# A change to a kernel

A Trainium2 kernel in Tile. Each change is traced through the code before it is run; then its result is given, and at the end why.

## The reference

~~~python
import jax, jax.numpy as jnp
from jax import lax
import numpy as np
D_MODEL = 1024
BATCH = 1
SEQ = 512
DEPTH = 1
GRID_W = 64
EPS = 1e-6
NEG_INF = -1e30
NA_HEADS = 8
NA_HEAD_DIM = 64
NA_WIN_H = 8
NA_WIN_W = 16
NA_QBLOCK_W = 16
NA_BAND_W = NA_QBLOCK_W + NA_WIN_W
NA_WIDTH = NA_HEADS * NA_HEAD_DIM
MLA_HEADS = 8
MLA_QK_NOPE = 64
MLA_QK_ROPE = 32
MLA_V_DIM = 64
MLA_Q_LORA = 256
MLA_KV_LORA = 128
MLA_QBLOCK = 128
MLA_WIDTH = MLA_HEADS * MLA_V_DIM
ROPE_THETA = 10000.0
MIX_WIDTH = NA_WIDTH + MLA_WIDTH
D_IN = 3 * NA_WIDTH + MLA_Q_LORA + MLA_KV_LORA + MLA_QK_ROPE
D_FF = 2816
kernel_name = "hybrid_na_mla_macaron_block"
def rms_norm(x, g):
    xf = x.astype(jnp.float32)
    y = xf * lax.rsqrt(jnp.mean(xf * xf, axis=-1, keepdims=True) + EPS)
    return (y * g.astype(jnp.float32)).astype(x.dtype)
def swiglu(h, w_gu, w_down):
    gate, up = jnp.split(h @ w_gu, 2, axis=-1)
    return (jax.nn.silu(gate) * up) @ w_down
def grid_rope_tables(seq):
    t = jnp.arange(seq)
    row = (t // GRID_W).astype(jnp.float32)
    col = (t % GRID_W).astype(jnp.float32)
    n_freq = MLA_QK_ROPE // 4
    inv_freq = 1.0 / (ROPE_THETA ** (jnp.arange(n_freq, dtype=jnp.float32) / n_freq))
    ang = jnp.concatenate([row[:, None] * inv_freq[None, :], col[:, None] * inv_freq[None, :]], axis=-1)
    return jnp.cos(ang), jnp.sin(ang)
def apply_rope(x, cos, sin):
    xf = x.astype(jnp.float32)
    x1, x2 = jnp.split(xf, 2, axis=-1)
    return jnp.concatenate([x1 * cos - x2 * sin, x2 * cos + x1 * sin], axis=-1).astype(x.dtype)
def neighbourhood_attention(q, k, v, rpb):
    B, S, H, D = q.shape
    R = S // GRID_W
    KH = min(NA_WIN_H, R)
    NCB = GRID_W // NA_QBLOCK_W
    rows = jnp.arange(R)
    row_start = jnp.clip(rows - KH // 2, 0, R - KH)
    key_rows = row_start[:, None] + jnp.arange(KH)
    c0 = jnp.arange(NCB) * NA_QBLOCK_W
    band_start = jnp.clip(c0 - NA_WIN_W // 2, 0, GRID_W - NA_BAND_W)
    key_cols = band_start[:, None] + jnp.arange(NA_BAND_W)
    q_cols = c0[:, None] + jnp.arange(NA_QBLOCK_W)
    win_start = jnp.clip(q_cols - NA_WIN_W // 2, 0, GRID_W - NA_WIN_W)
    kc = key_cols[:, None, :]
    col_mask = (kc >= win_start[..., None]) & (kc < win_start[..., None] + NA_WIN_W)
    row_off = key_rows - rows[:, None] + (NA_WIN_H - 1)
    col_off = jnp.clip(kc - q_cols[:, :, None] + (NA_WIN_W - 1), 0, 2 * NA_WIN_W - 2)
    bias = rpb.astype(jnp.float32)[:, row_off[:, None, None, :, None], col_off[None, :, :, None, :]]
    bias = bias.transpose(1, 2, 0, 3, 4, 5)
    bias = jnp.where(col_mask[:, None, :, None, :], bias, NEG_INF)
    qg = q.reshape(B, R, NCB, NA_QBLOCK_W, H, D)
    ridx = key_rows[:, None, :, None]
    cidx = key_cols[None, :, None, :]
    kg = k.reshape(B, R, GRID_W, H, D)[:, ridx, cidx]
    vg = v.reshape(B, R, GRID_W, H, D)[:, ridx, cidx]
    s = jnp.einsum('brnqhd,brnijhd->brnhqij', qg, kg).astype(jnp.float32) * (D ** -0.5)
    s = s + bias[None]
    sh = s.shape
    p = jax.nn.softmax(s.reshape(sh[:-2] + (sh[-2] * sh[-1],)), axis=-1).reshape(sh)
    o = jnp.einsum('brnhqij,brnijhd->brnqhd', p.astype(v.dtype), vg)
    return o.reshape(B, S, H * D)
def latent_attention(c_q, c_kv, k_rope, q_norm_g, w_uq, kv_norm_g, w_ukv, cos, sin):
    B, S, _ = c_q.shape
    H = MLA_HEADS
    q = (rms_norm(c_q, q_norm_g) @ w_uq).reshape(B, S, H, MLA_QK_NOPE + MLA_QK_ROPE)
    q_nope, q_rot = jnp.split(q, [MLA_QK_NOPE], axis=-1)
    kv = (rms_norm(c_kv, kv_norm_g) @ w_ukv).reshape(B, S, H, MLA_QK_NOPE + MLA_V_DIM)
    k_nope, v = jnp.split(kv, [MLA_QK_NOPE], axis=-1)
    q_rot = apply_rope(q_rot, cos[:, None, :], sin[:, None, :])
    k_rot = apply_rope(k_rope, cos, sin)
    scale = (MLA_QK_NOPE + MLA_QK_ROPE) ** -0.5
    nqb = S // MLA_QBLOCK
    def block(args):
        qn, qr = args
        s = (jnp.einsum('bqhd,bkhd->bhqk', qn, k_nope)
             + jnp.einsum('bqhd,bkd->bhqk', qr, k_rot)).astype(jnp.float32) * scale
        p = jax.nn.softmax(s, axis=-1)
        return jnp.einsum('bhqk,bkhd->bqhd', p.astype(v.dtype), v)
    qn_b = q_nope.reshape(B, nqb, MLA_QBLOCK, H, MLA_QK_NOPE).swapaxes(0, 1)
    qr_b = q_rot.reshape(B, nqb, MLA_QBLOCK, H, MLA_QK_ROPE).swapaxes(0, 1)
    o = lax.map(block, (qn_b, qr_b))
    return o.swapaxes(0, 1).reshape(B, S, H * MLA_V_DIM)
def setup_inputs(seed: int = 0) -> dict:
    key = jax.random.key(seed)
    ks = iter(jax.random.split(key, 32))
    def w(shape, fan_in):
        return jax.random.normal(next(ks), shape, jnp.float32) * (fan_in ** -0.5)
    def gain(n):
        return 1.0 + 0.05 * jax.random.normal(next(ks), (DEPTH, n), jnp.float32)
    L = DEPTH
    return {
        "x": jax.random.normal(next(ks), (BATCH, SEQ, D_MODEL), jnp.float32),
        "ffn1_pre_g": gain(D_MODEL),
        "ffn1_w_gu": w((L, D_MODEL, 2 * D_FF), D_MODEL),
        "ffn1_w_down": w((L, D_FF, D_MODEL), D_FF),
        "ffn1_post_g": gain(D_MODEL),
        "mix_pre_g": gain(D_MODEL),
        "w_in": w((L, D_MODEL, D_IN), D_MODEL),
        "na_rpb": 0.1 * jax.random.normal(next(ks), (L, NA_HEADS, 2 * NA_WIN_H - 1, 2 * NA_WIN_W - 1), jnp.float32),
        "mla_q_norm_g": gain(MLA_Q_LORA),
        "mla_w_uq": w((L, MLA_Q_LORA, MLA_HEADS * (MLA_QK_NOPE + MLA_QK_ROPE)), MLA_Q_LORA),
        "mla_kv_norm_g": gain(MLA_KV_LORA),
        "mla_w_ukv": w((L, MLA_KV_LORA, MLA_HEADS * (MLA_QK_NOPE + MLA_V_DIM)), MLA_KV_LORA),
        "na_out_norm_g": gain(NA_WIDTH),
        "mla_out_norm_g": gain(MLA_WIDTH),
        "w_out": w((L, MIX_WIDTH, D_MODEL), MIX_WIDTH),
        "mix_post_g": gain(D_MODEL),
        "ffn2_pre_g": gain(D_MODEL),
        "ffn2_w_gu": w((L, D_MODEL, 2 * D_FF), D_MODEL),
        "ffn2_w_down": w((L, D_FF, D_MODEL), D_FF),
        "ffn2_post_g": gain(D_MODEL),
    }
def reference(x, ffn1_pre_g, ffn1_w_gu, ffn1_w_down, ffn1_post_g, mix_pre_g, w_in, na_rpb,
              mla_q_norm_g, mla_w_uq, mla_kv_norm_g, mla_w_ukv, na_out_norm_g, mla_out_norm_g,
              w_out, mix_post_g, ffn2_pre_g, ffn2_w_gu, ffn2_w_down, ffn2_post_g):
    B, S, _ = x.shape
    cos, sin = grid_rope_tables(S)
    split_at = [NA_WIDTH, 2 * NA_WIDTH, 3 * NA_WIDTH,
                3 * NA_WIDTH + MLA_Q_LORA, 3 * NA_WIDTH + MLA_Q_LORA + MLA_KV_LORA]
    h = x
    for l in range(DEPTH):
        f = swiglu(rms_norm(h, ffn1_pre_g[l]), ffn1_w_gu[l], ffn1_w_down[l])
        h = h + 0.5 * rms_norm(f, ffn1_post_g[l])
        z = rms_norm(h, mix_pre_g[l]) @ w_in[l]
        q_na, k_na, v_na, c_q, c_kv, k_rope = jnp.split(z, split_at, axis=-1)
        hs = (B, S, NA_HEADS, NA_HEAD_DIM)
        o_na = neighbourhood_attention(q_na.reshape(hs), k_na.reshape(hs), v_na.reshape(hs), na_rpb[l])
        o_mla = latent_attention(c_q, c_kv, k_rope, mla_q_norm_g[l], mla_w_uq[l],
                                 mla_kv_norm_g[l], mla_w_ukv[l], cos, sin)
        mixed = jnp.concatenate([rms_norm(o_na, na_out_norm_g[l]),
                                 rms_norm(o_mla, mla_out_norm_g[l])], axis=-1) @ w_out[l]
        h = h + rms_norm(mixed, mix_post_g[l])
        f = swiglu(rms_norm(h, ffn2_pre_g[l]), ffn2_w_gu[l], ffn2_w_down[l])
        h = h + 0.5 * rms_norm(f, ffn2_post_g[l])
    return h
_drawn_inputs = setup_inputs
def setup_inputs(seed=0):
    import zlib
    import numpy as np
    out = dict(_drawn_inputs(seed))
    spreads = {}
    factors = {'ffn2_post_g': 3.595}
    for name, (base, spread) in spreads.items():
        noise = np.random.default_rng([zlib.crc32(name.encode()), seed]).standard_normal(out[name].shape)
        drawn = base * np.exp(spread * noise) if base else spread * noise
        out[name] = __import__('jax').numpy.asarray(drawn.astype(out[name].dtype))
    for name, factor in factors.items():
        out[name] = (out[name] * factor).astype(out[name].dtype)
    return out
~~~

## The kernel

This version passes the check below. Parts that the changes do not touch are left out, as marked.

~~~python
import math
from bisect import bisect_left, bisect_right
from contextlib import ExitStack
from heapq import heapify, heappop, heappush
import numpy as np
import concourse.bass as bass
import concourse.tile as tile
from concourse import mybir
from concourse._compat import with_exitstack
F32 = mybir.dt.float32
F32R = mybir.dt.float32r
AF = mybir.ActivationFunctionType
ALU = mybir.AluOpType
AX = mybir.AxisListType
P = 128
D = 1024
S = 512
NT = S // P
KD = D // P
FF = 2816
NFC = FF // P
GW = 64
GR = 8
EPS = 1e-6
NH = 8
TAIL = 4
class Ring:
    def __init__(self, items):
        self.items = items
        self.i = 0
    def get(self):
        r = self.items[self.i % len(self.items)]
        self.i += 1
        return r
class Plan:
    ahead, margin = 250, 0
    TAIL = {"ACT": 95, "DVE": 75, "POOL": 45, "PE": 176}
    LAG = {"ACT": 60, "DVE": 50, "POOL": 85, "PE": 120, "SP": 60}
    def __init__(self, tc):
        self.tc, self.ops, self.maps = tc, [], {}
        nc = tc.nc
        self.engines = {"ACT": nc.scalar, "DVE": nc.vector, "POOL": nc.gpsimd, "PE": nc.tensor, "SP": nc.sync}
    def engine(self, name):
        plan = self
        class Engine:
            def __getattr__(self, op):
                return lambda *a, **k: plan.add(name, op, a, k)
        return Engine()
# ... lines 49 to 103 left out
        kind = lambda x: x.tensor.name.rsplit("_", 1)[0]
        size = math.prod(c for _, c in list(outs[0].ap))
        big = [x for x in ins if math.prod(c for _, c in list(x.ap)[1:]) > 1]
# ... lines 107 to 130 left out
        left, after = self.left[back][:], self.after[back]
# ... lines 132 to 195 left out
    def issue(self, rounds=6):
        n = len(self.ops)
        f = [[] for _ in range(n)]
        b = [list(o[4]) for o in self.ops]
        for j, d in enumerate(b):
            for i in d:
                f[i].append(j)
        self.after = f, b
        self.left = [len(x) for x in b], [len(x) for x in f]
        prio, best = list(range(n)), None
        for r in range(rounds):
            start = self.place(prio, 0)
            if best is None or self.span < best[0]:
                best = self.span, start
            late = self.place([-s for s in start], 1)
# ... lines 211 to 215 left out
def r_(ap):
    return ap.bitcast(F32R)
@with_exitstack
def hybrid_block(ctx, tc, A, out):
    nc = tc.nc
    plan = Plan(tc)
    ACT, DVE, POOL, PE, SP = (plan.engine(e) for e in ("ACT", "DVE", "POOL", "PE", "SP"))
    NCOL, N32 = 53184, 14144
    sb = ctx.enter_context(tc.tile_pool(name="sb", bufs=1))
    pp = ctx.enter_context(tc.tile_pool(name="pp", bufs=1, space=bass.MemoryType.PSUM))
    dp = ctx.enter_context(tc.tile_pool(name="dp", bufs=1, space=bass.MemoryType.DRAM))
    m32 = sb.tile([P, N32], F32, name="m32")
    mem = sb.tile([P, NCOL - N32], F32R, name="memr").bitcast(F32)
    at = [0, 0]
    psum = pp.tile([P, 8 * 512], F32, name="psum")
    h1 = dp.tile([S, D], F32, name="h1")
    h2 = dp.tile([S, D], F32, name="h2")
    gd = [dp.tile([NFC * P, S], F32, name=f"gd{i}") for i in range(2)]
    def bank(i, n=512):
        return psum[:, i * 512 : i * 512 + n]
    def new(n):
        at[0] += n
        assert at[0] <= N32
        return m32[:, at[0] - n : at[0]]
    def newr(n):
        at[1] += n
        assert at[1] <= NCOL - N32
        return mem[:, at[1] - n : at[1]]
    ident = new(P)
    tokt = new(NT * 64).rearrange("p (n c) -> p n c", n=NT)
    gout = new(8)
    ones = new(2)
    ors = [new(8) for _ in range(2)]
    nhalf = new(1)
    zero = new(1)
    stat = Ring([new(8) for _ in range(24)])
    raws = Ring([new(1024) for _ in range(3)])
    his = Ring([newr(1024) for _ in range(4)])
    los = Ring([newr(1024) for _ in range(4)])
    big = new(5248)
    gbuf, scr = big[:, :2048], big[:, 2048:]
    def cut(n, k, o=0):
        return Ring([scr[:, o + i * n : o + (i + 1) * n] for i in range(k)])
    tmps = cut(1024, 3)
    sqr = scr[:, 2688:3200]
    bst = Ring([new(8) for _ in range(8)])
    gbs = Ring([gbuf[:, :1024], gbuf[:, 1024:]])
    hall = new(4096)
    h = [hall[:, n * 1024 : (n + 1) * 1024] for n in range(NT)]
    tbl = h[3][:, 512:]
    mask = h[2][:, 512:768]
    tts = [new(1024)]
    R0 = at[1]
    def reg(o, n):
        assert R0 + o + n <= NCOL - N32
        return mem[:, R0 + o : R0 + o + n]
    xb = [0, 4096]
    def xt(k, t0, t1):
        out = []
        for a in range(2):
            o = a * 2048 + k * 256
            if t1 <= 256 or t0 >= 256:
                out.append(reg(xb[t0 // 256] + o + t0 % 256, t1 - t0))
            else:
                v = reg(xb[0] + o, 256)
                out.append(bass.AP(tensor=v.tensor, offset=v.offset, ap=[v.ap[0], [xb[1] - xb[0], 2], [1, 256]]))
        return out
    DVE.memset(nhalf, -0.5)
    DVE.memset(ones, 1.0)
    DVE.memset(zero, 0.0)
    def load_g(name, n=1024):
        t = gbs.get()
        v = A[name]
        SP.dma_start(t[:, :n], bass.AP(tensor=v.tensor, offset=v.offset, ap=[[0, P], [1, n]]))
        return t
    def split(dst_hi, dst_lo, src, eng=DVE):
        ACT.copy(r_(dst_hi), src)
        eng.tensor_tensor(r_(dst_lo), src, dst_hi, ALU.subtract)
    def fetch(src, n=1024):
        raw = raws.get()[:, :n]
        SP.dma_start(raw, src)
        return raw
    def load_w(src, n=1024, eng=DVE, raw=None, to=None):
        raw = fetch(src, n) if raw is None else raw
        hi, lo = to or (his.get()[:, :n], los.get()[:, :n])
        split(hi, lo, raw, eng)
        return hi, lo
    def mm(ps, a, b, start, stop):
        return PE.matmul(ps, r_(a), r_(b), start=start, stop=stop, skip_group_check=True)
    def mm3(ps, a, b, start, stop):
        mm(ps, a[0], b[0], start, False)
        mm(ps, a[0], b[1], False, False)
        mm(ps, a[1], b[0], False, stop)
    def rstd(ms, st=stat):
        r = st.get()[:, 0:1]
        POOL.tensor_tensor(r, ms, nhalf, ALU.pow)
        return r
    def row_rms(src, scratch, scale, eps, st=stat):
        s = st.get()
        ACT.activation(scratch, src, AF.Square, scale=scale, accum_out=s[:, 0:1])
        DVE.tensor_scalar(s[:, 1:2], s[:, 0:1], eps, None, ALU.add)
        return rstd(s[:, 1:2], st)
    def norm(n, g, t=None, sq=None, st=stat):
        t = tmps.get() if t is None else t
        r = row_rms(h[n], t if sq is None else sq, 1.0 / 32, EPS, st)
        DVE.scalar_tensor_tensor(t, h[n], r, g, ALU.mult, ALU.mult)
        return t
    def put_xT(n, t, banks, raw=None):
        for hf in range(2):
            b = bank(banks[hf])
            for k in range(4):
                kk = hf * 4 + k
                PE.transpose(b[:, k * P : (k + 1) * P], t[:, kk * P : (kk + 1) * P], ident)
            bv = b.rearrange("p (k t) -> p k t", k=4)
            d = [
                reg(xb[n // 2] + a * 2048 + hf * 1024, 1024).rearrange("p (k t) -> p k t", k=4)[
                    :, :, (n % 2) * P : (n % 2 + 1) * P
                ]
                for a in range(2)
            ]
            split(d[0], d[1], bv)
            if raw is not None:
                ACT.copy(raw[:, hf * 512 : hf * 512 + 512], b)
    def ffn(w_gu, w_dn, gpost, on_tile, L, first, resid, mid_tile=None, rs=None):
        direct, steps = L["direct"], L["steps"]
        gdr = gd[0 if rs is not None else 1].rearrange("(c p) t -> c p t", p=P)
        ws = {}
        def load_gu(c):
            for u in range(2):
                i = 2 * c + u
                hi, lo = load_w(w_gu[i], **L["own"].get(i, {}))
                ws[c, u] = (hi.rearrange("p (k j) -> p k j", k=KD), lo.rearrange("p (k j) -> p k j", k=KD))
        def gate_up(cs, spans, nxt):
            pb = {(c, u): bank((4 + 2 * c + u) % 8) for c in cs for u in range(2)}
            for i, (t0, t1) in enumerate(spans):
                for c in cs:
                    order = [(k, u) for u in range(2) for k in range(KD)]
                    for k, u in sorted(order) if c in by_k else order:
                        wh, wl = ws[c, u]
                        mm3(pb[c, u][:, t0:t1], (wh[:, k, :], wl[:, k, :]), xt(k, t0, t1),
                            k == 0 and i == 0, k == KD - 1 and i == len(spans) - 1)
            nxt()
            for c in cs:
                tm = L["tmp"].get()
                sil, g = tm[:, :512], tm[:, 512:]
                if rs is None:
                    ACT.activation(sil, pb[c, 0], AF.Silu)
                else:
                    DVE.tensor_tensor(sil, pb[c, 0], rs, ALU.mult)
                    ACT.activation(sil, sil, AF.Silu)
                    DVE.tensor_tensor(sil, sil, rs, ALU.mult)
                DVE.tensor_tensor(g, pb[c, 1], sil, ALU.mult)
                SP.dma_start(gdr[c], g)
        sums, sets = L["sums"], L["sets"]
        raw4 = []
        outs = [scr[:, 512 * i : 512 * i + 512] for i in range(6)]
        gates, ups = Ring(outs[2:4]), Ring(outs[4:6])
        A_ = {}
        def operands(c):
            m = sets[0 if c == direct else (NFC - 1 - c) % 3]
            sm = sums[L["order"](c)]
            if not raw4:
                o = raws.i % 3
                raw4.append(Ring([raws.items[o], tts[0], raws.items[(o + 1) % 3], raws.items[(o + 2) % 3]]))
            S1, S2, S3, S4 = (sm[:, 512 * i : 512 * i + 512] for i in range(4))
            rg, ru = raw4[0].get(), raw4[0].get()
            SP.dma_start(rg, w_gu[2 * c])
            SP.dma_start(ru, w_gu[2 * c + 1])
            a11, a12, a21, a22 = rg[:, :512], rg[:, 512:], ru[:, :512], ru[:, 512:]
            hi = lambda i, j: m[:, 512 * i : 512 * j]
            lo = lambda i, j: m[:, 3584 + 512 * i : 3584 + 512 * j]
            eng = DVE if c < direct + 2 else POOL
            eng.tensor_tensor(S1, a21, a22, ALU.add)
            split(hi(0, 2), lo(0, 2), rg)
            eng.tensor_tensor(S2, S1, a11, ALU.subtract)
            eng.tensor_tensor(S3, a11, a21, ALU.subtract)
            split(hi(2, 3), lo(2, 3), a22)
            split(hi(3, 5), lo(3, 5), sm[:, 512:1536])
            eng.tensor_tensor(S4, a12, S2, ALU.subtract)
            split(hi(5, 6), lo(5, 6), S1)
            split(hi(6, 7), lo(6, 7), S4)
            A_[c] = [(hi(i, i + 1), lo(i, i + 1)) for i in range(7)]
        def winograd(c):
            b0 = (4 * c) % 8
            al, be, ga, de = (bank(b0 + i) for i in range(4))
            l, r = slice(0, 256), slice(256, 512)
            B = L["B"]
            def prod(ps, i, b):
                ah, al_ = A_[c][i]
                bh, bl = (v.rearrange("p (k t) -> p k t", k=4) for v in B[b])
                for k in range(4):
                    ks = slice(k * P, k * P + P)
                    mm3(ps, (ah[:, ks], al_[:, ks]), (bh[:, k, :], bl[:, k, :]), k == 0, k == 3)
            prod(al[:, l], 0, "11")
            prod(be[:, r], 3, "T2")
            prod(be[:, l], 1, "21")
            prod(ga[:, l], 4, "T3")
            prod(ga[:, r], 5, "T1")
            prod(de[:, l], 2, "T4")
            prod(de[:, r], 6, "22")
            if c + 1 < NFC:
                operands(c + 1)
            p1, u2, u34 = outs[0][:, l], outs[0][:, r], outs[1]
            G, U = gates.get(), ups.get()
            two = lambda x: x.rearrange("p (a t) -> p a t", a=2)
            twice = lambda x: bass.AP(tensor=x.tensor, offset=x.offset, ap=[x.ap[0], [0, 2], [1, 256]])
            pair = lambda x, y: bass.AP(tensor=x.tensor, offset=x.offset, ap=[x.ap[0], [y.offset - x.offset, 2], [1, 256]])
            ACT.copy(p1, al[:, l])
            DVE.tensor_tensor(pair(G[:, l], u2), two(be), twice(p1), ALU.add)
            DVE.tensor_tensor(two(u34), two(ga), twice(u2), ALU.add)
            ACT.activation(G[:, l], G[:, l], AF.Silu)
            DVE.tensor_tensor(ga[:, r], ga[:, r], u34[:, l], ALU.add)
            DVE.tensor_tensor(de, de, u34, ALU.add)
            ACT.activation(G[:, r], de[:, r], AF.Silu)
            swap = lambda x: bass.AP(tensor=x.tensor, offset=x.offset + 256, ap=[x.ap[0], [-256, 2], [1, 256]])
            up = psum[:, (b0 + 2) * 512 + 256 : (b0 + 3) * 512 + 256]
            DVE.tensor_tensor(swap(U), two(up), swap(G), ALU.mult)
            SP.dma_start(gdr[c], U)
        def after(c):
            if 0 < c < direct - 1:
                load_gu(c + 1)
            for f in steps.get(c, ()):
                f()
            if c == direct - 1:
                operands(direct)
        by_k = ()
        if rs is None:
            spans = [(t, t + 256) for t in first]
            load_gu(0)
            load_gu(1)
            gate_up((0, 1), spans, lambda: after(1))
            gate_up((2,), spans, lambda: after(2))
        else:
            ws, by_k = first, (0, 1)
# ... lines 450 to 453 left out
        for c in range(direct, NFC):
            winograd(c)
        if rs is not None:
            ACT.activation(scr[:, 0:1], ups.items[(ups.i - 1) % 2][:, 0:1], AF.Exp)
        plain = [c for c in range(NFC - TAIL) if not any(p <= c < p + 6 for p in L["pairs"])]
        slots = {c: reg(L["slots"][0] + i % 3 * 1024, 1024) for i, c in enumerate(plain)}
        slots |= {c: reg(L["slots"][1] + (c - NFC + TAIL) * 1024, 1024) for c in range(NFC - TAIL, NFC)}
        gT = {}
        at = {(n, hf): 2 * n + hf for n in range(NT) for hf in range(2)}
        def load_gT(c):
            raw = half_g.get()
            SP.dma_start(raw, gdr[c])
            m = slots[c]
            gT[c] = (m[:, :512], m[:, 512:])
            split(m[:, :512], m[:, 512:], raw)
        half_g = Ring([gbuf[:, 1024:1536], gbuf[:, 1536:], tts[0][:, :512], tts[0][:, 512:]])
        def down(c, n, w, first, last, hfs=(0, 1)):
            t = slice(n * P, (n + 1) * P)
            for (a, b) in ((0, 0), (0, 1), (1, 0)):
                for hf in hfs:
                    mm(bank(at[n, hf]), gT[c][a][:, t], w[b][:, hf * 512 : hf * 512 + 512],
                       first and a + b == 0, last and a == 1)
        keep = [hall[:, 512 * i : 512 * i + 512] for i in range(8)]
        raw_w = Ring([scr[:, 1024 * i : 1024 * i + 1024] for i in range(3)])
        def weight_operands(i, c):
            m = reg(L["w_at"][i], 7168)
            r0 = raw_w.get()
            r1 = raws.get() if i == 1 else raw_w.get()
            for r, k in ((r0, c), (r1, c + 1)):
                SP.dma_start(r, w_dn[k * P : (k + 1) * P, :])
            b11, b12, b21, b22 = r0[:, :512], r0[:, 512:], r1[:, :512], r1[:, 512:]
            part = lambda i, j: (m[:, 512 * i : 512 * j], m[:, 3584 + 512 * i : 3584 + 512 * j])
            DVE.tensor_tensor(b12, b12, b11, ALU.subtract)
            split(*part(0, 1), b11)
            split(*part(1, 3), r1)
            DVE.tensor_tensor(b22, b22, b12, ALU.subtract)
            DVE.tensor_tensor(b11, b22, b11, ALU.subtract)
            DVE.tensor_tensor(b21, b21, b22, ALU.subtract)
            split(*part(3, 5), r0)
            split(*part(5, 7), r1)
            return {k: part(i, i + 1) for i, k in enumerate(("11", "21", "22", "T3", "T1", "T4", "T2"))}
        def gate_operands(i, c, n):
            m = [reg(o, 1024) for o in L["g_at"][i]]
            raw = half_g.get()
            for k in range(2):
                SP.dma_start(raw[:, 256 - 256 * k : 512 - 256 * k], gdr[c + k][:, n * P : (n + 2) * P])
            a12, a22, a11, a21 = (raw[:, P * k : P * k + P] for k in range(4))
            part = lambda i, j: (m[0][:, P * i : P * j], m[1][:, P * i : P * j])
            split(*part(0, 3), raw[:, :384])
            POOL.tensor_tensor(a21, a11, a21, ALU.subtract)
            POOL.tensor_tensor(a22, a22, a21, ALU.subtract)
            POOL.tensor_tensor(a12, a12, a22, ALU.subtract)
            POOL.tensor_tensor(a11, a22, a11, ALU.add)
            split(*part(3, 7), raw)
            return {k: part(i, i + 1) for i, k in enumerate(("12", "22", "11", "S4", "S2", "S1", "S3"))}
        def down_pairs(c0):
            x, y = sorted((at[n, 0] // 4, n) for n in (0, 2))
            x, y = x[1], y[1]
            gs = Ring(range(4))
            W = [weight_operands(i, c0 + 2 * i) for i in range(3)]
            for i in range(4):
                ACT.copy(keep[i], bank(4 + i))
            for n in (x, y):
                for i in range(3):
                    G = gate_operands(gs.get(), c0 + 2 * i, n)
                    for b, l, r in ((0, "12", "21"), (1, "S4", "22"), (2, "22", "T4"), (4, "11", "11"),
                                    (5, "S2", "T2"), (6, "S3", "T3"), (7, "S1", "T1")):
                        mm3(bank(b), G[l], W[i][r], b > 3 and i == 0, i == 2)
                to = [keep[6], keep[0], keep[1], keep[2]] if n == x else [bank(i) for i in range(4)]
                p1, u2, u3, u4, u5 = (keep[i] for i in (4, 5, 7, 4, 5))
                back = (lambda i: ACT.copy(bank(i), keep[i])) if n == x else lambda i: None
                add = lambda o, a, b: DVE.tensor_tensor(o, a, b, ALU.add)
                ACT.copy(p1, bank(4))
                add(u2, bank(5), p1)
                add(to[0], bank(0), p1)
                back(0)
                add(u3, bank(6), u2)
                add(u4, bank(7), u2)
                add(to[1], bank(1), u4)
                back(1)
                add(u5, bank(7), u3)
                add(to[2], bank(2), u3)
                back(2)
                add(to[3], bank(3), u5)
                back(3)
            for i, k in enumerate((6, 0, 1, 2)):
                ACT.copy(bank(4 + i), keep[k])
            for i in range(4):
                at[y + i // 2, i % 2], at[x + i // 2, i % 2] = i, 4 + i
        g = load_g(gpost)
        w01 = []
        for c in range(2):
            w01.append(load_w(w_dn[c * P : (c + 1) * P, :]))
            load_gT(c)
        for ns in ((0, 1), (2, 3)):
            for c in range(2):
                for n in ns:
                    down(c, n, w01[c], c == 0, False)
        c = 2
        while c < NFC - TAIL:
            if c in L["pairs"]:
                down_pairs(c)
                c += 6
                continue
            w = load_w(w_dn[c * P : (c + 1) * P, :])
            load_gT(c)
            for n in range(NT):
                down(c, n, w, c == 0, False)
            c += 1
        for n in range(NT):
            SP.dma_start(h[n], resid(n))
        ws = []
        for c in range(NFC - TAIL, NFC):
            ws.append(load_w(w_dn[c * P : (c + 1) * P, :]))
            load_gT(c)
        ts, sqs = cut(1024, 2), cut(512, 2, 2048)
        for n in range(NT):
            s = stat.get()
            t = ts.get()
            for hf in range(2):
                c = slice(hf * 512, hf * 512 + 512)
                for i, k in enumerate(range(NFC - TAIL, NFC)):
                    down(k, n, ws[i], False, i == TAIL - 1, (hf,))
                if hf == 0 and mid_tile:
                    mid_tile(n)
                f = bank(2 * n + hf)
                ACT.activation(sqs.get(), f, AF.Square, scale=1.0 / 16, accum_out=s[:, hf : hf + 1])
                if hf:
                    DVE.tensor_scalar(s[:, 2:3], s[:, 0:1], s[:, 1:2], 4 * EPS, ALU.add, ALU.add)
                DVE.tensor_tensor(t[:, c], f, g[:, c], ALU.mult)
            r = rstd(s[:, 2:3])
            for hf in range(2):
                c = slice(hf * 512, hf * 512 + 512)
                DVE.scalar_tensor_tensor(h[n][:, c], t[:, c], r, h[n][:, c], ALU.mult, ALU.add)
            on_tile(n, t)
    def wino_steps(x, B, like):
        at = {"11": (0, 0), "21": (1, 0), "22": (1, 1), "T1": (0, 0), "T2": (1, 1), "T3": (0, 1), "T4": (1, 0)}
        def put(name):
            return lambda: split(like(B[name][0]), like(B[name][1]), x(*at[name]))
        def less(eng, a, b, out):
            return lambda: eng.tensor_tensor(x(*out), x(*a), x(*b), ALU.subtract)
        sums = {
            "T1": less(DVE, (0, 1), (0, 0), (0, 0)), "T3": less(DVE, (1, 1), (0, 1), (0, 1)),
            "T2": less(DVE, (1, 1), (0, 0), (1, 1)), "T4": less(DVE, (1, 0), (1, 1), (1, 0)),
        }
        return put, sums
    def tok_rows(v, n):
        return bass.AP(tensor=v.tensor, offset=v.offset + n * 16 * D, ap=[[D, 16], [GW * D, GR], [1, D]])
    def load_bias(i):
        v = A["rpb"]
        for c in range(16):
            src = bass.AP(tensor=v.tensor, offset=v.offset + i * 15 * 256 + 8 + c, ap=[[256, GR], [64, 32], [1, 32]])
            SP.dma_start(tts[i][GR * c : GR * c + GR, :], src)
    xall = big[:, 1024:5120].rearrange("p (k t) -> p k t", k=KD)
    xraw = [xall[:, k, :] for k in range(KD)]
    rs, one, gcol = gbuf[:, :512], tts[0][:, :P], tts[0][:, P : P + KD]
    wraw = [raws.get() for _ in range(3)] + [gbuf[:, :1024]]
    DVE.memset(one, 1.0)
    for _ in range(11):
        PE.matmul(bank(3, P), one, one, start=True, stop=True, skip_group_check=True)
    ws1 = {}
    for c in range(2):
        for u in range(2):
            ws1[c, u] = [x.get().rearrange("p (k j) -> p k j", k=KD) for x in (his, los)]
    def two(c, x, k0, k1):
        v, w = x[2 * c], x[2 * c + 1]
        return bass.AP(tensor=v.tensor, offset=v.offset + k0 * P,
                       ap=[v.ap[0], [w.offset - v.offset, 2], [1, (k1 - k0) * P]])
    def load_wx(c, k0, k1, eng=SP):
        eng.dma_start(two(c, wraw, k0, k1), A["ffn1_w_gu"][2 * c : 2 * c + 2].rearrange("u p c -> p u c")[:, :, k0 * P : k1 * P])
    def split_wx(c, k0, k1, eng=ACT):
        hi, lo, src = (two(c, x, k0, k1) for x in (his.items, los.items, wraw))
        if eng is ACT:
            ACT.copy(r_(hi), src)
        else:
            DVE.tensor_copy(r_(hi), src)
        DVE.tensor_tensor(r_(lo), src, hi, ALU.subtract)
    def load_xT(k0, k1):
        SP.dma_start(xall[:, k0:k1, :], A["xT"][k0:k1].rearrange("k p t -> p k t"))
    def split_xT(k):
        hi, lo = (
            bass.AP(tensor=v.tensor, offset=v.offset, ap=[v.ap[0], [xb[1] - xb[0], 2], [1, 256]])
            for v in (reg(xb[0] + a * 2048 + k * 256, 256) for a in range(2))
        )
        src = xraw[k].rearrange("p (a t) -> p a t", a=2)
        ACT.activation(r_(hi), src, AF.Copy, scale=gcol[:, k : k + 1])
        DVE.scalar_tensor_tensor(r_(lo), src, gcol[:, k : k + 1], hi, ALU.mult, ALU.subtract)
    ACT.dma_start(gcol, A["ffn1_pre_g"])
    load_wx(0, 0, 1)
# ... lines 643 to 649 left out
    load_wx(1, 2, 4)
    load_wx(0, 4, KD)
    load_xT(4, 6)
    load_wx(1, 4, KD)
    load_xT(6, 8)
    split_wx(0, 0, 1, DVE)
# ... lines 656 to 659 left out
    for k in (2, 4, 6):
        for c in range(2):
            if k < 6:
                split_wx(c, k, 4 if k < 4 else KD)
        split_xT(k)
        split_xT(k + 1)
    SP.dma_start(ident, A["ident"])
    for n in range(NT):
        SP.dma_start(h[n], tok_rows(A["x"], n))
    for n in range(NT):
        r = row_rms(h[n], psum[:, :1024], 1.0 / 32, EPS)
        dg = gbuf[:, 512 + n * P : 512 + (n + 1) * P]
        DVE.tensor_scalar_mul(dg, ident, r)
        PE.matmul(bank(3)[:, n * P : (n + 1) * P], one, dg, start=n == 0, stop=n == NT - 1, skip_group_check=True)
    ACT.copy(rs, bank(3))
    gm, mixt = [], {}
    wv = []
    def load_wv():
        gm.append(load_g("mix_pre_g"))
        for u in range(4):
            o = 18432 + 2048 * u
            wv.append(load_w(A["w_v"][u], to=(reg(o, 1024), reg(o + 1024, 1024))))
    def mix_xT(n):
        put_xT(n, mixt[n], (2 * n, 2 * n + 1))
    def mid1(n):
        if n == 0:
            load_wv()
            load_bias(0)
        if n > 1:
            mix_xT(n - 2)
    def after1(n, t):
        mixt[n] = t
        SP.dma_start(h1[n * P : (n + 1) * P, :], h[n])
        mixt[n] = norm(n, gm[0], mixt[n], psum[:, 2 * n * 512 : (2 * n + 2) * 512])
    def pairs(spots):
        return {k: (reg(a, 1024), reg(b, 1024)) for k, (a, b) in spots.items()}
    his_los = mem[:, :7168]
    B1 = pairs({k: (8192 + 2048 * i, 9216 + 2048 * i) for i, k in enumerate(("11", "21", "22", "T1", "T2", "T3", "T4"))})
    def scale(k):
        return lambda: DVE.scalar_tensor_tensor(xraw[k], xraw[k], gcol[:, k : k + 1], rs, ALU.mult, ALU.mult)
    put, sums = wino_steps(lambda i, j: xall[:, 4 * i : 4 * i + 4, 256 * j : 256 * j + 256], B1,
                           lambda v: v.rearrange("p (k t) -> p k t", k=4))
# ... lines 702 to 716 left out
    def nb():
        return prb.get()
    V = reg(8192, 4096).rearrange("p (n c) -> p n c", n=NT)
    def put_v(V, n, ps):
        v = V[:, n, :]
        f = lambda o, s: bass.AP(tensor=v.tensor, offset=v.offset + o, ap=[v.ap[0], [256, 4], [s, 2], [1, 64]])
        split(f(0, 192), f(64, 64), ps.rearrange("p (j e d) -> p j e d", j=4, e=2))
# ... lines 724 to 726 left out
        ps = bank(2 * n)
# ... lines 728 to 760 left out
    Q_AT = (7168, 5120, 18432, 19456, 20480, 12288, 13312, 25600)
    W_AT = ((4096, 4608, 6144, 6656), (7168, 7680, 21504, 22016), (18432, 18944, 22528, 23040), (23552, 24064, 15872, 17920))
    sqs = [h[0][:, 512:], tts[0][:, :512]]
    def put_o(j, ps, c0=0):
# ... lines 765 to 768 left out
        ACT.activation(r_(hi), ps, AF.Copy, scale=gout[:, j : j + 1])
        DVE.scalar_tensor_tensor(r_(lo), ps, gout[:, j : j + 1], hi, ALU.mult, ALU.subtract)
        acc = sqs[g][:, c0 : c0 + w]
        def square(o):
            if g:
                POOL.tensor_tensor(o, ps, ps, ALU.mult)
            else:
                ACT.activation(o, ps, AF.Square)
# ... lines 777 to 783 left out
    def o_rstd(g, ns):
        b = bank(trb.get(), 8)
        w = 2 * len(ns)
        for i, v in enumerate((sqs[g], sqr)):
            for n, t in enumerate(ns):
                PE.matmul(b[:, 2 * n : 2 * n + 2], v[:, t * P : (t + 1) * P], ones, start=i + n == 0,
                          stop=i == 1, skip_group_check=True)
        s = stat.get()[:, :w]
        DVE.tensor_scalar(s, b[:, :w], 1.0 / 512, EPS, ALU.mult, ALU.add)
        r = ors[g][:, 2 * ns[0] : 2 * ns[0] + w]
        POOL.tensor_tensor(r, s, nhalf.to_broadcast([P, w]), ALU.pow)
        return ors[g][:, ::2]
    def by_column(l, k, o, outs):
        DVE.reciprocal(l[:, :k], l[:, :k])
        v = bass.AP(tensor=l.tensor, offset=l.offset, ap=[l.ap[0], [1, k], [0, 64]])
        POOL.tensor_copy(o.rearrange("p (k c) -> p k c", k=k), v)
        for n, out in enumerate(outs):
            PE.transpose(out, o[:, n * P : (n + 1) * P], ident)
    def na_bias(hd):
        tt = tts[hd // 4].rearrange("p (r j c) -> p r j c", r=GR, j=4)[:, :, hd % 4, :]
        tm = tmr.get()
        rev = tt[:, ::-1, ::-1].rearrange("p r c -> p c r")
        f = lambda x: x.rearrange("p (c r) -> p c r", r=GR)
        z = zero.to_broadcast([P, 16, GR])
        POOL.tensor_tensor(f(tm[:, :256]), f(mask), rev, ALU.subtract)
        for p, o in ((slice(0, 64), 0), (slice(64, P), 16)):
            POOL.tensor_tensor(f(tm[p, 256:]), z[p], rev[p, o : o + 16, :], ALU.subtract)
        return tm
    tmr = Ring([gbuf[:, 384 * i : 384 * i + 384] for i in range(3)])
    tms = {}
    def na_pair(j):
# ... lines 815 to 818 left out
        for e in range(2):
# ... lines 820 to 827 left out
            for n in range(NT):
# ... lines 829 to 847 left out
                L = sc.shape[-1]
# ... lines 849 to 892 left out
        SP.dma_start(t, bass.AP(tensor=v.tensor, offset=v.offset + o, ap=[[0, P], [1, t.shape[-1]]]))
# ... lines 894 to 896 left out
        ps = bank(nb(), 416)
# ... lines 898 to 907 left out
        r1, r2 = r[:, 0:1], r[:, 1:2]
# ... lines 909 to 930 left out
    raw = raws.get()
# ... lines 932 to 938 left out
        ps = bank(prep.get())
# ... lines 940 to 942 left out
    Q = {}
    wq = {}
    def q_weights(u):
        raw = raws.get()
        to, src = raw.rearrange("p (i c) -> p i c", i=8), A["w_uq"][u].rearrange("p (i c) -> p i c", i=8)
        for o, c0, c1 in ((0, 0, 96), (96, 80, 96), (112, 64, 80)):
            SP.dma_start(to[:, :, o : o + c1 - c0], src[:, :, c0:c1])
        wq[u] = [x.rearrange("p (k h c) -> p k h c", k=2, h=4) for x in load_w(None, raw=raw)]
    def q_head(hd):
        hi, lo = wq[hd // 4]
        i = hd % 4
        ps = bank(prep.get())
        for k in range(2):
            mm3(ps, (hi[:, k, i, :], lo[:, k, i, :]), (cTh[k], cTl[k]), k == 0, k == 1)
        q = reg(Q_AT[hd], 1024)
        Q[hd] = (q[:, :512], q[:, 512:])
        DVE.tensor_tensor(ps, ps, tbl, ALU.mult)
        split(q[:, :512], q[:, 512:], ps)
# ... lines 961 to 969 left out
    def rope_rows(hd):
        k = cT[64:128, :, 3, :]
        d = kbuf[hd][0][64:128, :]
        step = kbuf[hd][1].offset - kbuf[hd][0].offset
        o = r_(bass.AP(tensor=d.tensor, offset=d.offset, ap=[d.ap[0], [step, 2], [1, 512]]))
        POOL.dma_start(o, r_(k))
    def k_pair(j):
        ps = bank(prep.get())
        w = [a[:, j * P : (j + 1) * P] for a in wk]
        mm3(ps, w, (cTh[2], cTl[2]), True, True)
        for e in range(2):
            hd = 2 * j + e
            kh, kl = kbuf[hd]
            split(kh[0:64], kl[0:64], ps[e * 64 : e * 64 + 64, :])
    def mla_pair(j, hf):
        po = bank(pob.get())
        c0 = hf * 256
        o = osr.get()
        l = stat.get()
        for e in range(2):
# ... lines 990 to 994 left out
            for n in (2 * hf, 2 * hf + 1):
# ... lines 996 to 1003 left out
                bt = bank(trb.get())
                for m in range(NT):
                    PE.transpose(bt[:, m * P : (m + 1) * P], sc[:, m * P : (m + 1) * P], ident)
                t = slice(n % 2 * P, (n % 2 + 1) * P)
                split(ph[:, :, t], pl[:, :, t], bt.rearrange("p (m t) -> p m t", m=NT))
            pe = po[:, e * 256 : (e + 1) * 256]
            for m in range(NT):
                v = V2[:, m, hd * P : (hd + 1) * P]
                mm(pe, v, ph[:, m, :], e == 0 and m == 0, False)
                mm(pe, v, pl[:, m, :], False, m == NT - 1)
            a, b = e * 64, 64 - e * 64
            ACT.copy(o[a : a + 64], pe[b : b + 64])
            DVE.tensor_tensor(o[a : a + 64], pe[a : a + 64], o[a : a + 64], ALU.add)
        r = rowb.get()
        by_column(l, 4, tts[0][:, 512:768], [r[:, :P], r[:, P:]])
        DVE.tensor_tensor(o, r, o, ALU.mult)
        put_o(4 + j, o, c0)
    scb, trb, pob, prb = Ring((0, 1)), Ring((2, 3)), Ring((4,)), Ring((5, 6))
    rowb = Ring([bank(7)[:, :256], bank(7)[:, 256:]])
    pts = Ring([reg(8192, 2048), reg(10240, 2048)])
    half, osr = cut(512, 4), cut(256, 2, 2048)
    def w_out_a(n, hf):
        t, c = slice(n * P, (n + 1) * P), slice(hf * 512, hf * 512 + 512)
        ps = bank(nb())
        for j in range(4):
            oh, ol = oT[j]
            mm3(ps, (oh[:, t], ol[:, t]), (wa[j][0][:, c], wa[j][1][:, c]), j == 0, j == 3)
        ACT.activation(h[n][:, c], ps, AF.Copy, scale=rA[:, n : n + 1])
    def w_b(j):
        to = [reg(o, 512) for o in W_AT[j]]
        step = [b - a for a, b in zip(W_AT[j][::2], W_AT[j][1::2])]
        raw = fetch(A["w_out"][4 + j]).rearrange("p (a c) -> p a c", a=2)
        hi, lo = (bass.AP(tensor=x.tensor, offset=x.offset, ap=[x.ap[0], [d, 2], [1, 512]])
                  for x, d in zip(to[::2], step))
        split(hi, lo, raw, POOL)
        return to[:2], to[2:]
    def w_out_b(n, b0, hr):
        t = slice(n * P, (n + 1) * P)
        mx = h[n]
        SP.dma_start(hr, h1[n * P : (n + 1) * P, :])
        ps = psum[:, b0 * 512 : b0 * 512 + 1024]
        for j in range(4):
            oh, ol = oT[4 + j]
            for hf in range(2):
                c = slice(hf * 512, hf * 512 + 512)
                mm3(ps[:, c], (oh[:, t], ol[:, t]), (wb[j][0][hf], wb[j][1][hf]), j == 0, j == 3)
        DVE.scalar_tensor_tensor(mx, ps, rB[:, n : n + 1], mx, ALU.mult, ALU.add)
        sq = reg(14336, 1)
        sq = r_(bass.AP(tensor=sq.tensor, offset=sq.offset, ap=[sq.ap[0], [2048, 2], [1, 512]]))
        r = row_rms(mx.rearrange("p (a c) -> p a c", a=2), sq, 1.0 / 32, EPS, bst)
        DVE.tensor_tensor(mx, mx, gp, ALU.mult)
        DVE.scalar_tensor_tensor(mx, mx, r, hr, ALU.mult, ALU.add)
        SP.dma_start(h2[n * P : (n + 1) * P, :], mx)
        r = row_rms(mx.rearrange("p (a c) -> p a c", a=2), sq, 1.0 / 32, EPS, bst)
        DVE.scalar_tensor_tensor(hr, mx, r, gn, ALU.mult, ALU.mult)
        put_xT(n, hr, (2, 3), mx)
# ... lines 1060 to 1063 left out
    rope_rows(NH - 1)
    wa = [load_w(A["w_out"][j], eng=POOL) for j in range(4)]
    gp, gn = load_g("mix_post_g"), load_g("ffn2_pre_g")
    wb = [w_b(0)]
    parts = [(n, hf) for n in (2, 3, 0, 1) for hf in range(2)]
    for i, (j, hf) in enumerate(((0, 1), (0, 0), (1, 1), (1, 0), (2, 1), (3, 1))):
        mla_pair(j, hf)
        for _ in range((2, 1, 1, 1, 2, 1)[i]):
            w_out_a(*parts.pop(0))
        if i == 1:
            wb.append(w_b(1))
        if i == 3:
            wb += [w_b(2), w_b(3)]
    rB = o_rstd(1, (2, 3))
    xb[1] = 26624
    mla_pair(2, 0)
    w_out_b(2, 5, raws.get())
    mla_pair(3, 0)
    w_out_b(3, 5, raws.get())
    ACT.activation(scr[:, 0:1], half.items[3][:, 0:1], AF.Silu)
    o_rstd(1, (0, 1))
    w_out_b(0, 5, tmps.get())
    w_out_b(1, 0, tmps.get())
    def after2(n, t):
        for hf in range(2):
            c = slice(hf * 512, hf * 512 + 512)
            SP.dma_start(tok_rows(out, n)[:, :, c], h[n][:, c])
    B2 = pairs({"11": (xb[0], xb[0] + 2048), "21": (xb[0] + 1024, xb[0] + 3072), "22": (xb[1] + 1024, xb[1] + 3072)}
               | {k: (4096 + 2048 * i, 5120 + 2048 * i) for i, k in enumerate(("T1", "T2", "T3", "T4"))})
    h4 = hall.rearrange("p (n k t) -> p n k t", n=NT, k=KD)
    put, sums = wino_steps(lambda i, j: h4[:, 2 * j : 2 * j + 2, 4 * i : 4 * i + 4, :], B2,
                           lambda v: v.rearrange("p (k n t) -> p n k t", k=4, n=2))
    steps2 = {1: [sums["T1"], sums["T3"], sums["T2"], put("T1"), sums["T4"]], 2: [put("T2"), put("T3"), put("T4")]}
    L2 = {
        "tmp": cut(1024, 3), "sums": (hall[:, :2048], gbuf),
        "sets": (reg(12288, 7168), reg(19456, 7168), his_los), "B": B2, "steps": steps2, "direct": 3,
        "own": {4: {"to": (reg(20480, 1024), reg(24576, 1024)), "eng": POOL}},
        "order": lambda c: c % 2,
        "pairs": (3, 12), "w_at": (0, 7168, 23552), "g_at": ((14336, 15360), (16384, 17408), (18432, 22528), (19456, 20480)),
        "slots": (19456, 0),
    }
    ffn(A["ffn2_w_gu"], A["ffn2_w_down"], "ffn2_post_g", after2, L2, (256, 0), lambda n: h2[n * P : (n + 1) * P, :])
    plan.issue()
def _tables():
    c = np.arange(S) // GR
    r = np.arange(S) % GR
    inv = (1.0 / (np.float32(10000.0) ** (np.arange(8, dtype=np.float32) / np.float32(8)))).astype(np.float32)
    ang = np.concatenate([r[:, None].astype(np.float32) * inv, c[:, None].astype(np.float32) * inv], -1)
    cos = np.cos(ang.astype(np.float64))
    sin = np.sin(ang.astype(np.float64))
# ... lines 1114 to 1118 left out
    tbl[112:128] = scale * sin.T
    tok = np.concatenate([cos, cos, -sin, sin], -1).reshape(NT, P, 64).transpose(1, 0, 2)
    ci = np.arange(P) // GR
    kc = np.arange(32)
    bad = (kc[None] < ci[:, None]) | (kc[None] >= ci[:, None] + 16)
    m = np.repeat(np.where(bad, 1e30, 0.0), GR, axis=1)
    f = lambda a: np.ascontiguousarray(a, dtype=np.float32)
    return {"ident": f(np.eye(P)), "tbl": f(tbl), "tokt": f(tok.reshape(P, NT * 64)), "mask": f(m)}
def _layout(inputs):
    a = {k: np.asarray(v) for k, v in inputs.items()}
    x = a["x"].reshape(GR, GW, KD, P)
    d = {"x": a["x"].reshape(S, D), "xT": x.transpose(2, 3, 1, 0).reshape(KD, P, S)}
    for n in ("ffn1", "ffn2"):
        w = a[n + "_w_gu"].reshape(KD, P, 2, NFC, P)
        d[n + "_w_gu"] = w.transpose(3, 2, 1, 0, 4).reshape(2 * NFC, P, 1024)
        d[n + "_w_down"] = a[n + "_w_down"].reshape(FF, D)
    for n in ("ffn1_pre_g", "ffn1_post_g", "mix_pre_g", "mix_post_g", "ffn2_pre_g", "ffn2_post_g"):
        d[n] = a[n].reshape(1, D)
    d["ffn1_pre_g"] = a["ffn1_pre_g"].reshape(KD, P).T
    w = a["w_in"].reshape(KD, P, 1952)
    qk = w[:, :, :1024].reshape(KD, P, 2, 4, P)
    d["w_qk"] = qk.transpose(3, 2, 1, 0, 4).reshape(8, P, 1024)
    d["w_v"] = w[:, :, 1024:1536].reshape(4, 2, P, 512).transpose(0, 2, 1, 3).reshape(4, P, 1024)
# ... lines 1142 to 1152 left out
def kernel(**inputs):
    import concourse.bacc as bacc
    from concourse.bass_utils import run_bass_kernel_spmd
    nc = bacc.Bacc("TRN2", target_bir_lowering=False, num_devices=1)
    arrays, aps = {}, {}
    for name, a in _layout(inputs).items():
        arrays["in_" + name] = a
        aps[name] = nc.dram_tensor("in_" + name, a.shape, mybir.dt.from_np(a.dtype), kind="ExternalInput").ap()
    out = nc.dram_tensor("out_0", (S, D), F32, kind="ExternalOutput").ap()
# ... lines 1162 to 1166 left out
~~~

## The check

Each version is built for the chip and then run in the instruction-level simulator with its race detector on. The run must end, and the outputs must be finite and agree with the reference within bounds. A version can fail by a data race, a semaphore race, a deadlock, NaN or inf, wrong values, a read of memory that it has not written, or a refusal by the build. The simulator fills memory that was never written with NaN and refuses most reads of bytes that still belong to an earlier tile. Tile gives a tile its slot at its first write; tiles of one tag take their slots in the order in which the code first writes them, while other ready work may be reordered; a deadlock over slots is found when the kernel is built. The race detector takes semaphore waits and drains, with what follows from them, as order. Queue order serves between TensorE's matmuls and transposes, except in the row-tile case below; on another engine it does not order a compute instruction's write after an earlier compute instruction's read, whatever the distance. It also counts as data races, when nothing orders them, two engines on one PSUM bank and 32-partition quadrant, reads included; two matmuls from different row tiles of one tiling mode into one bank and quadrant; and two Pool instructions in which different Q7 cores both read or both write the same 16 partitions, the cores being counted from each operand's start partition. A wait on an engine's compute instruction covers its earlier compute instructions. Most reads of SBUF or PSUM bytes last written under another tensor's name are refused, padding included.

## Change 1, to the kernel above

~~~diff
--- before.py
+++ after.py
@@ -283,8 +283,8 @@
     DVE.memset(nhalf, -0.5)
     DVE.memset(ones, 1.0)
     DVE.memset(zero, 0.0)
-    def load_g(name, n=1024):
-        t = gbs.get()
+    def load_g(name, n=1024, to=None):
+        t = gbs.get() if to is None else to
         v = A[name]
         SP.dma_start(t[:, :n], bass.AP(tensor=v.tensor, offset=v.offset, ap=[[0, P], [1, n]]))
         return t
@@ -466,7 +466,7 @@
             m = slots[c]
             gT[c] = (m[:, :512], m[:, 512:])
             split(m[:, :512], m[:, 512:], raw)
-        half_g = Ring([gbuf[:, 1024:1536], gbuf[:, 1536:], tts[0][:, :512], tts[0][:, 512:]])
+        half_g = Ring([tts[0][:, :512], tts[0][:, 512:], gbuf[:, :512], gbuf[:, 512:1024]])
         def down(c, n, w, first, last, hfs=(0, 1)):
             t = slice(n * P, (n + 1) * P)
             for (a, b) in ((0, 0), (0, 1), (1, 0)):
@@ -474,24 +474,23 @@
                     mm(bank(at[n, hf]), gT[c][a][:, t], w[b][:, hf * 512 : hf * 512 + 512],
                        first and a + b == 0, last and a == 1)
         keep = [hall[:, 512 * i : 512 * i + 512] for i in range(8)]
-        raw_w = Ring([scr[:, 1024 * i : 1024 * i + 1024] for i in range(3)])
+        raw_w = Ring([big[:, 1024:3072], big[:, 3072:5120]])
         def weight_operands(i, c):
             m = reg(L["w_at"][i], 7168)
-            r0 = raw_w.get()
-            r1 = raws.get() if i == 1 else raw_w.get()
-            for r, k in ((r0, c), (r1, c + 1)):
-                SP.dma_start(r, w_dn[k * P : (k + 1) * P, :])
-            b11, b12, b21, b22 = r0[:, :512], r0[:, 512:], r1[:, :512], r1[:, 512:]
+            raw = raw_w.get()
+            b12, b11, b21, b22 = (raw[:, 512 * k : 512 * k + 512] for k in range(4))
+            turned = bass.AP(tensor=b11.tensor, offset=b11.offset, ap=[b11.ap[0], [-512, 2], [1, 512]])
+            SP.dma_start(turned, w_dn[c * P : (c + 1) * P, :].rearrange("p (a t) -> p a t", a=2))
+            SP.dma_start(raw[:, 1024:], w_dn[(c + 1) * P : (c + 2) * P, :])
             part = lambda i, j: (m[:, 512 * i : 512 * j], m[:, 3584 + 512 * i : 3584 + 512 * j])
             DVE.tensor_tensor(b12, b12, b11, ALU.subtract)
-            split(*part(0, 1), b11)
-            split(*part(1, 3), r1)
+            split(*part(0, 3), raw[:, 512:])
             DVE.tensor_tensor(b22, b22, b12, ALU.subtract)
-            DVE.tensor_tensor(b11, b22, b11, ALU.subtract)
-            DVE.tensor_tensor(b21, b21, b22, ALU.subtract)
-            split(*part(3, 5), r0)
-            split(*part(5, 7), r1)
-            return {k: part(i, i + 1) for i, k in enumerate(("11", "21", "22", "T3", "T1", "T4", "T2"))}
+            both = raw[:, 512:1536].rearrange("p (a t) -> p a t", a=2)
+            twice = bass.AP(tensor=b22.tensor, offset=b22.offset, ap=[b22.ap[0], [0, 2], [1, 512]])
+            DVE.tensor_tensor(both, both, twice, ALU.subtract)
+            split(*part(3, 7), raw)
+            return {k: part(i, i + 1) for i, k in enumerate(("11", "21", "22", "T1", "T3", "T4", "T2"))}
         def gate_operands(i, c, n):
             m = [reg(o, 1024) for o in L["g_at"][i]]
             raw = half_g.get()
@@ -500,8 +499,8 @@
             a12, a22, a11, a21 = (raw[:, P * k : P * k + P] for k in range(4))
             part = lambda i, j: (m[0][:, P * i : P * j], m[1][:, P * i : P * j])
             split(*part(0, 3), raw[:, :384])
-            POOL.tensor_tensor(a21, a11, a21, ALU.subtract)
-            POOL.tensor_tensor(a22, a22, a21, ALU.subtract)
+            POOL.tensor_tensor(a21, a21, a11, ALU.subtract)
+            POOL.tensor_tensor(a22, a22, a21, ALU.add)
             POOL.tensor_tensor(a12, a12, a22, ALU.subtract)
             POOL.tensor_tensor(a11, a22, a11, ALU.add)
             split(*part(3, 7), raw)
@@ -540,7 +539,6 @@
                 ACT.copy(bank(4 + i), keep[k])
             for i in range(4):
                 at[y + i // 2, i % 2], at[x + i // 2, i % 2] = i, 4 + i
-        g = load_g(gpost)
         w01 = []
         for c in range(2):
             w01.append(load_w(w_dn[c * P : (c + 1) * P, :]))
@@ -565,7 +563,9 @@
         ws = []
         for c in range(NFC - TAIL, NFC):
             ws.append(load_w(w_dn[c * P : (c + 1) * P, :]))
+            half_g.i -= 2 * (half_g.i % 4 > 1)
             load_gT(c)
+        g = load_g(gpost, to=gbuf[:, :1024])
         ts, sqs = cut(1024, 2), cut(512, 2, 2048)
         for n in range(NT):
             s = stat.get()
~~~

### Trace

1. Hunks in order.
   - `load_g` gains `to=None`; with `to` given, `gbs.get()` is not called.
   - `half_g` becomes the two halves of `tts[0]`, then `gbuf[:, :512]` and `gbuf[:, 512:1024]`; it used `gbuf[:, 1024:]` before.
   - `raw_w` becomes two 2048-column views of `big`, at 1024 and 3072.
   - `weight_operands` uses one buffer in the order b12, b11, b21, b22, a DMA with step -512, splits of 1536 and 2048 columns, one fused subtraction, and T1 before T3 in the name list. It no longer takes `raws.get()` for `i == 1`.
   - `gate_operands` flips one subtraction and turns another into an add.
   - `g = load_g(gpost)` before `w01` is removed.
   - In the tail, `half_g.i` is stepped back, and `g = load_g(gpost, to=gbuf[:, :1024])` follows the last `load_gT`.

2. Weight algebra. Before the change, b12 became T1 = b12-b11, b22 became T2 = b22-T1, b11 became T3 = T2-b11, and b21 became T4 = b21-T2. In the new code `raw[:, 512:]` holds b11, b21, b22 when `split(*part(0, 3), ...)` reads it, which matches the names "11", "21", "22". The fused op gives b11-T2 = -T3 and b21-T2 = T4. The buffer then reads T1, -T3, T4, T2, in the order of the new names. T3 alone changes sign.

3. Gate algebra. Before: S3 = a11-a21, S2 = a22-S3, S4 = a12-S2, S1 = S2+a11. Now a21 holds a21-a11 = -S3, a22 + (-S3) is the same S2, and S4 and S1 follow unchanged. Bank 6 is the only user of either flipped operand: `(6, "S3", "T3")`. The product (-S3)(-T3) is the old one, so the two flips cancel.

4. Shapes and legality. `turned` starts at b11 (column 512 of the buffer) with step -512 and count 2, so source half 0 lands at 512 and half 1 at 0. That is b11 and b12 as named. Each destination element is named once and dim 0 steps partitions only. The Trainium skill requires partitions to come from dim 0 and names no sign limit for a DMA's later steps, so some doubt about the build remains. Negative steps already occur on compute operands (`swap`), though that is not a DMA. `twice` has step 0 on an input only. The fused op writes exactly over its own in0, and its in1 (b22) lies outside `both`. `part(3, 7)` is 2048 wide, and its lo half ends at 7168, inside `m`.

5. Extents in `big` (5248 columns). The slots of `raw_w` are 1024:3072 and 3072:5120; `half_g` uses 0:1024 and `tts[0]`. They are disjoint, and `ts` and `sqs` in `scr` are first written after the pairs. For i = 0, 1, 2 the slots go 0, 1, 0, and reuse of slot 0 is a write after reads of the same tile's bytes, which Tile tracks. Earlier users of 0:1024 in the first feed-forward are `rs` and `dg`; `rs` is read in `gate_up` and in `scale`, ahead of `down`.

6. Ring of the tail. `half_g.i -= 2 * (half_g.i % 4 > 1)` pulls an index with residue 2 or 3 back to 0 or 1, so the four tail loads use only the `tts[0]` halves. Is any `gbuf[:, :1024]` gate still unread when `g` is loaded? The earlier `load_gT` calls and pair operands were consumed by splits traced before, so the DMA of `g` waits for those readers. `load_bias(0)` overwrites `tts[0]` in `mid1(0)`, later than the tail splits in the trace, so it waits as well.

7. `raws` now advances one step fewer per `down_pairs` group. `operands` takes its ring from `raws.i % 3` and every other printed user gets its slot and fills it first, so a shifted rotation changes only which slot is used.

8. `gbs` is another ring whose count changes. `gbs = Ring([gbuf[:, :1024], gbuf[:, 1024:]])`. In the old code the first feed-forward's `g` must have come from slot 0: it was loaded before `w01`, and `half_g` then wrote `gbuf[:, 1024:]` while `g` was still to be read. So `gbs.i` is even at that point, whatever the unseen lines did before it. The next `get` was `load_wv`'s `gm.append(load_g("mix_pre_g"))`, which took slot 1.

9. In the new code `g` goes to `gbuf[:, :1024]` by `to=`, and `gbs.i` does not move. Where does `mix_pre_g` go now? The index is still even, so `load_g("mix_pre_g")` returns slot 0, `gbuf[:, :1024]`, the very bytes of `g`. No hunk touches `load_wv`, and nothing between the new load of `g` and `mid_tile` calls `gbs.get()`.

10. Order of the first tile, n = 0, hf = 0: the `down` matmuls, then `if hf == 0 and mid_tile: mid_tile(n)`. `mid1(0)` calls `load_wv()`, which traces the DMA of `mix_pre_g`. Only then comes `DVE.tensor_tensor(t[:, c], f, g[:, c], ALU.mult)`. The DMA is a later write over the load of `g`, and the multiply is a later read of that write. Both edges are tracked, so there is no race: every schedule makes the multiply read `mix_pre_g`. The call passing `mid1` is in lines left out, but `after1(0)` needs `gm[0]`, and the printed `mid1` is what fills it.

11. Size of the error. All four tiles are scaled by `mix_pre_g` in place of `ffn1_post_g`. Both are 1 + 0.05 times independent normals, so the gain is off by about 0.07 per column. With the factor 0.5 the residual is off by about 0.035 per element, and this runs on through the mixer and the second feed-forward, whose post gain is multiplied by 3.595. The code keeps near-fp32 accuracy with hi/lo splits, which suggests bounds well below a few percent. All values stay finite, since the bytes are written.

12. The second feed-forward. The later gets `gp` and `gn` now fall on swapped slots but still on two different ones. No `mid_tile` is passed there, and `g` is loaded after their last readers in the trace. That part closes.

13. Weighing. The negative-step DMA is a small possible build fault. The overlap of `g` with `mix_pre_g` is certain on every schedule and properly ordered, so no race or NaN should come ahead of it. The forecast is a finished run with finite outputs that differ from the reference, because the first post-norm uses the wrong gain.

Verdict before the run: it gives wrong values (chance of passing: 4 in 100).

### Result

The version gave wrong values.

~~~text
output 0 (1, 512, 1024): relative error 5.343e-02 (under 2e-2 is asked for); farthest at (0, 300, 822): -0.10124742984771729 for 0.62425696849823
~~~

## Trying a fix

Steps 9 and 10 found this fault: `mix_pre_g` lands in `gbuf[:, :1024]` over `g` before the post-norm multiply. Relative error 5.343e-02 against 2e-2 fits step 11's wrong gain. `load_wv` must name the other half, which also leaves the parity of `gbs` unchanged for later loads.

~~~diff
--- before.py
+++ after.py
@@ -676,5 +676,5 @@
     wv = []
     def load_wv():
-        gm.append(load_g("mix_pre_g"))
+        gm.append(load_g("mix_pre_g", to=gbuf[:, 1024:]))
         for u in range(4):
             o = 18432 + 2048 * u
~~~

`g` and `mix_pre_g` now lie in disjoint halves. The upper half belongs to slot 0 of `raw_w`, whose last split is traced earlier, so the load waits for it; `ts` and `sqs` start at column 2048 of `big`. Before change 1 two gets preceded the later ones, now none does, so `gp` and `gn` return to their former slots. No space is added. A smaller wrong value hidden under the gain error remains the main risk, and a small one. Chance of passing: 92 in 100.

The patched version passed the check.

The pass confirms the slot clash and shows that the rest of change 1 passes together with the patch; no hunk was tested alone, and the patched version was not run on a chip. The try's "two gets" and "none" count the printed lines only. Whatever the left-out lines take, two turns fewer leave a ring of two on the same slot, so `gp` and `gn` keep their slots. It cures the fault and gives up nothing of the change. "must name the other half" is too strong: an added turn of `gbs` before `load_wv` would do. `sqs` does not start at column 2048 of `big`: `cut(512, 2, 2048)` counts from `scr`, so it starts at 4096.

## Why change 1 failed

A view named directly does not move its ring: whoever calls `gbs.get()` next may receive the same bytes. Tile orders the accesses as the code writes them, so it cannot tell that the multiply was meant to read the earlier load. Before change 1, `g = load_g(gpost)` ahead of `w01` took a turn of the ring, which sent the mixer's gain to `gbuf[:, 1024:]`. A chip would be harmed too: the program's own ordered data flow feeds the wrong gain (not run).

The trace in hindsight. The forecast was right, and by the real cause: step 9 found that `gbs.i` does not move, and step 10 set the order. Step 5 is false in "Earlier users of 0:1024 in the first feed-forward are `rs` and `dg`": `wraw` ends with `gbuf[:, :1024]`, a third user, read by `split_wx` before `rs` is written. Its "slots go 0, 1, 0" holds for the first group; three takes from a ring of two make a second group 1, 0, 1. The algebra of steps 2 and 3 recounts correctly, and the patched version passed with it. The first result settles step 4's doubt about the build: the -512 step was accepted. Step 10 rested on a left-out call passing `mid1`, and step 11's bound was a guess; 2e-2 was asked for.

To carry over. When a load stops taking its turn from a rotating buffer ring and is given one of the ring's slots directly, find which slot the next take returns and whether that write comes before the last read of the directly placed data.
